# A change to a kernel

A Trainium2 kernel in Tile. Each change is traced through the code before it is run; then its result is given, and at the end why.

## The inputs

From the reference program:

~~~python
D_MODEL = 1024
BATCH = 1
SEQ = 1024
DEPTH = 1
CTX_LEN = 256
GRID_W = 64
D_MIX = D_MODEL
D_S5 = D_MIX // 2
S5_GROUP = 16
S5_GROUPS = D_S5 // S5_GROUP
S5_STATE = 64
D_GDN = D_MIX - D_S5
GDN_HEAD = 128
GDN_HEADS = D_GDN // GDN_HEAD
CHUNK = 64
CONV_K = 3
N_DIR = 2
P_IN = 2 * D_S5 + 4 * D_GDN + 2 * N_DIR * GDN_HEADS
DEEPNORM_ALPHA = (2.0 * DEPTH) ** 0.25
DEEPNORM_BETA = (8.0 * DEPTH) ** -0.25
LN_EPS = 1e-5
NORM_EPS = 1e-6
kernel_name = "hybrid_s5_gdn_prefix_dit_block"
_first_inputs = setup_inputs
_narrow_inputs = setup_inputs
~~~

The reference program's inputs, by name, type and shape:

~~~text
x: float32 [1, 1024, 1024]
c: float32 [1, 1024]
ctx: float32 [1, 256, 1024]
c_ctx: float32 [1024]
w_ada: float32 [1, 1024, 3072]
b_ada: float32 [1, 3072]
w_in: float32 [1, 1024, 3088]
s5_lambda_re: float32 [1, 2, 32, 64]
s5_lambda_im: float32 [1, 2, 32, 64]
s5_log_dt: float32 [1, 2, 32]
s5_b_re: float32 [1, 2, 32, 64, 16]
s5_b_im: float32 [1, 2, 32, 64, 16]
s5_c_re: float32 [1, 2, 32, 16, 64]
s5_c_im: float32 [1, 2, 32, 16, 64]
s5_d: float32 [1, 512]
w_glu: float32 [1, 512, 512]
b_glu: float32 [1, 512]
conv_w: float32 [1, 3, 3, 1536]
gdn_a_log: float32 [1, 2, 4]
gdn_dt_bias: float32 [1, 2, 4]
gdn_norm_w: float32 [1, 128]
w_out: float32 [1, 1024, 1024]
ln_g: float32 [1, 1024]
ln_b: float32 [1, 1024]
~~~

## The kernel

This version passes the check below. Parts that the changes do not touch are left out, as marked.

~~~python
import math
from contextlib import ExitStack
import concourse.bass as bass
import concourse.tile as tile
from concourse import mybir
from concourse.masks import make_identity
from concourse._compat import with_exitstack
F32 = mybir.dt.float32
F32R = mybir.dt.float32r
F16 = mybir.dt.float16
BF16 = mybir.dt.bfloat16
I32 = mybir.dt.int32
AF = mybir.ActivationFunctionType
ALU = mybir.AluOpType
AX = mybir.AxisListType
PSUM = bass.MemoryType.PSUM
P = 128
D = 1024
NK = D // P
LAT = 1024
CTX = 256
TOK = LAT + CTX
NG = 32
GC = 16
T8 = 8
NCH = LAT // T8
NCX = CTX // T8
NST = NCH + NCX
HEADS = 4
GW = 64
NT = TOK // P
GH = LAT // GW
MAGIC = 12582912.0
ALPHA = 2.0 ** 0.25
# ... lines 35 to 64 left out
):
    nc = tc.nc
    V, S, G, T, Q = nc.vector, nc.scalar, nc.gpsimd, nc.tensor, nc.sync
    per = ctx.enter_context(tc.tile_pool(name="per", bufs=1))
    pH, pW = ExitStack(), ExitStack()
    psA = pH.enter_context(tc.tile_pool(name="psA", bufs=4, space=PSUM))
    psW = pW.enter_context(tc.tile_pool(name="psW", bufs=2, space=PSUM, side="right"))
    def bankA(nm):
        return psA.tile([P, 512], F32, tag="acc", name=nm)
    def bankW(nm):
        return psW.tile([P, 512], F32, tag="w", name=nm)
    def bankE(nm):
        return psW.tile([P, 512], F32, tag="e", name=nm)
    def bc(ap, shape):
        return ap.to_broadcast(shape)
    ident = per.tile([P, P], F32, name="ident")
    make_identity(nc, ident)
    sel = per.tile([P, 2], F32, name="sel")
# ... lines 83 to 88 left out
    ones = per.tile([P, P], F32, name="ones")
    V.memset(ones, 1.0)
    id16 = per.tile([P, P], F16, name="id16")
    V.tensor_copy(id16, ident)
    idbf = per.tile([P, P], BF16, name="idbf")
    V.tensor_copy(idbf, ident)
    nid2k = per.tile([P, P], F16, name="nid2k")
    V.tensor_scalar(nid2k, ident, -2048.0, None, op0=ALU.mult)
    i1k = per.tile([P, P], F16, name="i1k")
    V.tensor_scalar(i1k, ident, 1024.0, None, op0=ALU.mult)
    tri = per.tile([P, 2, P], F32, name="tri")
    trir = per.tile([P, 2, P], F32R, name="trir")
    negm = per.tile([P, 2, P], BF16, name="negm")
    lvm = per.tile([P, 6, 2, 2, 64], BF16, name="lvm")
    bm2 = per.tile([P, P], F16, name="bm2")
    half = per.tile([P, 2, 7], F32, name="half")
    cond = per.tile([P, NK, 32], F32, name="cond")
    craw = per.tile([P, 2, NK], F32, name="craw")
    wba = per.tile([P, NK, 16], F32, name="wba")
    a8r = per.tile([P, NG, 2], F32, name="a8r")
    a8i = per.tile([P, NG, 2], F32, name="a8i")
    gam = per.tile([P, TOK // P, 16], F32, name="gam")
    cwt = per.tile([P, 12, 9], F32, name="cwt")
# ... lines 112 to 121 left out
    def quads(n):
        return [(i, min(4, n - i)) for i in range(0, n, 4)]
    def mm3(ps, lh, ll, rh, rl, first, last):
        T.matmul(ps, ll, rh, start=first, stop=False)
        T.matmul(ps, lh, rl, start=False, stop=False)
        return T.matmul(ps, lh, rh, start=False, stop=last)
    hp = pH.enter_context(tc.tile_pool(name="hp", bufs=1))
    pC = ExitStack()
    hc = pC.enter_context(tc.tile_pool(name="hc", bufs=1))
    wp = pW.enter_context(tc.tile_pool(name="wp", bufs=1, side="right"))
    ld = pW.enter_context(tc.tile_pool(name="ld", bufs=2, side="right"))
    cvp = pW.enter_context(tc.tile_pool(name="cvp", bufs=2, side="right"))
    pr = ExitStack()
    sp = pr.enter_context(tc.tile_pool(name="sp", bufs=1, side="right"))
    trs = sp.tile([P, 2, P], F32, tag="efv", name="trs", bufs=1)
    V.memset(tri, 1.0)
    V.memset(trs, 1.0)
    for t, i, base, cm, step in ((tri, 0, 0, -1, 1), (tri, 1, 0, 1, -1), (trs, 1, -1, -1, 1), (trs, 0, -1, 1, -1)):
# ... lines 140 to 150 left out
    def hblk(k, t0, tn):
        if t0 < LAT:
            return h_hi[k][:, t0:t0 + tn], h_lo[k][:, t0:t0 + tn]
        return c_hi[k][:, t0 - LAT:t0 - LAT + tn], c_lo[k][:, t0 - LAT:t0 - LAT + tn]
    def c5(shape, nm, tag):
        return cvp.tile(shape, F32, tag=tag, name=nm)
    def wslot(nm, dt=F32R):
        return wp.tile([P, 2048], dt, tag="w8", name=nm, bufs=2)
    def u4(nm, dt=F32, n=1024):
        return ld.tile([P, n], dt, tag="u4", name=nm, bufs=4)
    def wr4(nm):
        return ld.tile([P, 1024], F32, tag="wr", name=nm, bufs=2)
    s5 = {}
    def s5_lam():
        lnat = sp.tile([NG, 2, P], F32, name="lnat")
        dt = sp.tile([P, NG], F32, name="dt")
        for d in range(2):
            S.dma_start(lnat[:, 0, d * 64:(d + 1) * 64], lam_re[0, d])
            S.dma_start(lnat[:, 1, d * 64:(d + 1) * 64], lam_im[0, d])
            S.dma_start(dt[d * 64:(d + 1) * 64, :], log_dt[0, d:d + 1, :].to_broadcast([64, NG]))
        return lnat, dt
    def s5_lamT(lnat, dt):
        pl = bankW("pl")
        for i in range(2):
            T.transpose(pl[:, i * NG:(i + 1) * NG], lnat[:, i, :], ident[:NG, :NG])
        lam = sp.tile([P, 2, NG], F32, name="lam")
        V.tensor_copy(lam, pl[:, :2 * NG].rearrange("p (a b) -> p a b", a=2))
        s5.update(dt=dt, lam=lam, spk=sp.tile([P, 8, 336], F32, name="spk"))
    def s5_load():
        bn = []
        for i, src in enumerate((b_re, b_im)):
            for d in range(2):
                bn.append(ld.tile([NG, 1024], F32, tag="wr" if i == 0 else "u4", name=f"bn{i}{d}", bufs=4 if i else 2))
                Q.dma_start(bn[-1], src[0, d].rearrange("g p c -> g (p c)"))
        cnt = sp.tile([P, 2, 4, P], F32, tag="etc", name="cnt", bufs=2)
# ... lines 186 to 206 left out
    def s5_small():
        lr, li, dt = s5["lam"][:, 0, :], s5["lam"][:, 1, :], s5["dt"]
        ntmp = [0]
        def tmp():
            ntmp[0] += 1
            return sp.tile([P, NG], F32, tag="s5t", name=f"s5t{ntmp[0]}", bufs=14)
        def rnd(src, mul, add=0.0):
            o = tmp()
            if add:
                V.tensor_scalar(o, src, mul, add, op0=ALU.mult, op1=ALU.add)
                V.tensor_scalar(o, o, MAGIC, None, op0=ALU.add)
            else:
                V.tensor_scalar(o, src, mul, MAGIC, op0=ALU.mult, op1=ALU.add)
            V.tensor_scalar(o, o, -MAGIC, None, op0=ALU.add)
            return o
        def pexp(src):
# ... lines 223 to 228 left out
            ki = sp.tile([P, NG], I32, tag="s5i", name=f"s5i{ntmp[0]}", bufs=2)
# ... lines 230 to 241 left out
        mag = sp.tile([P, NG], F32, name="mag")
# ... lines 243 to 247 left out
        V.scalar_tensor_tensor(out=r, in0=kf, scalar=-1.5703125, in1=y, op0=ALU.mult, op1=ALU.add)
        V.scalar_tensor_tensor(out=r, in0=kf, scalar=-4.837512969970703125e-4, in1=r, op0=ALU.mult, op1=ALU.add)
        V.scalar_tensor_tensor(out=r, in0=kf, scalar=-7.54978995489188216e-8, in1=r, op0=ALU.mult, op1=ALU.add)
# ... lines 251 to 255 left out
        V.scalar_tensor_tensor(out=sn, in0=sn, scalar=-1.6666654611e-1, in1=z, op0=ALU.add, op1=ALU.mult)
        V.scalar_tensor_tensor(out=sn, in0=sn, scalar=1.0, in1=r, op0=ALU.add, op1=ALU.mult)
# ... lines 258 to 260 left out
        V.scalar_tensor_tensor(out=cs, in0=cs, scalar=4.166664568298827e-2, in1=z, op0=ALU.add, op1=ALU.mult)
        V.scalar_tensor_tensor(out=cs, in0=cs, scalar=-0.5, in1=z, op0=ALU.add, op1=ALU.mult)
        V.tensor_scalar(cs, cs, 1.0, None, op0=ALU.add)
        f4 = rnd(kf, 0.25, -0.375)
        q4 = tmp()
        V.scalar_tensor_tensor(out=q4, in0=f4, scalar=-4.0, in1=kf, op0=ALU.mult, op1=ALU.add)
        hb = rnd(q4, 0.5, -0.25)
        b0 = tmp()
        V.scalar_tensor_tensor(out=b0, in0=hb, scalar=-2.0, in1=q4, op0=ALU.mult, op1=ALU.add)
# ... lines 270 to 274 left out
        pw = sp.tile([P, 2, 9, NG], F32, name="pw")
# ... lines 276 to 282 left out
        V.tensor_tensor(t1, t1, t2, op=ALU.subtract)
# ... lines 284 to 302 left out
        V.tensor_tensor(t3, t3, t4, op=ALU.subtract)
        V.tensor_mul(wi, t3, den)
        m1 = sp.tile([P, NG, GC], F32, tag="efv", name="m1", bufs=1)
        def cmul(o0, x0, y0, n):
            yr = bc(pw[:, 0, y0:y0 + 1, :], [P, n, NG])
            yi = bc(pw[:, 1, y0:y0 + 1, :], [P, n, NG])
            xr, xi = pw[:, 0, x0:x0 + n, :], pw[:, 1, x0:x0 + n, :]
            u1 = m1.rearrange("p g c -> p (g c)")[:, :n * NG].rearrange("p (n g) -> p n g", n=n)
            V.tensor_mul(u1, xi, yi)
            V.tensor_mul(pw[:, 0, o0:o0 + n, :], xr, yr)
            V.tensor_tensor(pw[:, 0, o0:o0 + n, :], pw[:, 0, o0:o0 + n, :], u1, op=ALU.subtract)
            V.tensor_mul(u1, xi, yr)
            V.tensor_mul(pw[:, 1, o0:o0 + n, :], xr, yi)
            V.tensor_add(pw[:, 1, o0:o0 + n, :], pw[:, 1, o0:o0 + n, :], u1)
# ... lines 317 to 319 left out
        ep = sp.tile([P, 2, 8, NG], F32, name="ep")
# ... lines 321 to 331 left out
    def s5_mats():
        bn, cn, wr, wi, m1, ep, spk = (s5[n] for n in ("bn", "cn", "wr", "wi", "m1", "ep", "spk"))
        bt = sp.tile([P, 2, NG, GC], F32, tag="efc", name="bt", bufs=2)
# ... lines 335 to 352 left out
        def q4(t):
            return t.rearrange("p (q j) c -> p q j c", q=8)
# ... lines 355 to 360 left out
        V.tensor_tensor(bb[0], bb[0], mq, op=ALU.subtract)
# ... lines 362 to 365 left out
        s5.update(spk=spk, ep=ep)
    def cplx_chunk(cr, ci, pr, pi, conj, ch, tv, tg, E2):
        shp = [P, 4, 8, GC]
        cr, ci = bc(cr[:, :, None, :], shp), bc(ci[:, :, None, :], shp)
# ... lines 370 to 373 left out
        V.tensor_tensor(vr, cr, pr, op=ALU.mult)
        V.tensor_tensor(tv, ci, pi, op=ALU.mult)
        V.tensor_tensor(vr, vr, tv, op=ALU.add if conj else ALU.subtract)
# ... lines 377 to 419 left out
    def s5_inject():
        for q in range(8):
            ech = sp.tile([P, 4, 2, P], F32, tag="efc", name=f"e{q}", bufs=2)
            tv = sp.tile([P, 4, 8, GC], F32, tag="efv", name=f"e{q}v", bufs=1)
            tg = sp.tile([P, 4, 8, GC], F32, tag="efg", name=f"e{q}g", bufs=1)
# ... lines 425 to 427 left out
            et = sp.tile([P, 4, 2, P], F32, tag="etc", name=f"et{q}", bufs=2)
# ... lines 429 to 437 left out
    badd = per.tile([P, 16], F32, name="badd")
    brow = sp.tile([16, P], F32, name="brow")
# ... lines 440 to 464 left out
    def u_mm(hf, k):
        w = wu[hf, k // 2]
        for s in range(8):
            mm3(
                ups[hf][s // 2][:, (s % 2) * 256:(s % 2) * 256 + 256],
                h_hi[k][:, s:LAT:8], h_lo[k][:, s:LAT:8],
                w[:, 0, k % 2, :], w[:, 1, k % 2, :], k == 0 and s % 2 == 0, k == NK - 1 and s % 2 == 1,
            )
    pba = bankW("pba")
    for k in range(NK):
        xk = hp.tile([P, 8, P], F32, tag=f"hh{k}", name=f"xk{k}")
        xc = hc.tile([P, 2, P], F32, tag=f"ch{k}", name=f"xc{k}")
# ... lines 477 to 479 left out
        for i in range(2):
            if k < 4:
                w = hp.tile([P, NK, P], F32, tag=f"h{'hl'[i]}{4 + k}", name=f"wad{k}_{i}")
# ... lines 483 to 499 left out
        pas = ld.tile([P, 256], F32, tag="pas", name=f"pas{k}", bufs=1)
# ... lines 501 to 504 left out
        ss = ld.tile([P, 4], F32, tag="ss", name=f"ss{k}")
# ... lines 506 to 517 left out
        h_hi[k] = hp.tile([P, LAT], F32R, tag=f"hh{k}", name=f"h_hi{k}")
        V.tensor_copy(h_hi[k], raw[:, :LAT])
        h_lo[k] = hp.tile([P, LAT], F32R, tag=f"hl{k}", name=f"h_lo{k}")
        V.tensor_tensor(h_lo[k], raw[:, :LAT], h_hi[k].bitcast(F32), op=ALU.subtract)
        c_hi[k] = hc.tile([P, CTX], F32R, tag=f"ch{k}", name=f"c_hi{k}")
        V.tensor_copy(c_hi[k], raw[:, LAT:])
        c_lo[k] = hc.tile([P, CTX], F32R, tag=f"cl{k}", name=f"c_lo{k}")
# ... lines 525 to 538 left out
    def u_half(hf):
# ... lines 540 to 554 left out
        ucs = ld.tile([P, 2, 256], F32, tag="u4", name=f"ucs{hf}", bufs=4)
# ... lines 556 to 614 left out
    def recur(m0, m1):
        for m in range(m0, m1):
            prev, cur = ebuf[:, m - 1], ebuf[:, m]
            ta = rtp.tile([P, NG, 2], F32, tag="rta", name=f"rta{m}")
            tb = rtp.tile([P, NG, 2], F32, tag="rtb", name=f"rtb{m}")
            G.tensor_tensor(ta, prev, a8r, op=ALU.mult)
            G.tensor_tensor(tb, prev[:, :, ::-1], a8i, op=ALU.mult)
            G.tensor_tensor(ta, ta, cur, op=ALU.add)
            G.tensor_tensor(cur, ta, tb, op=ALU.add)
# ... lines 624 to 640 left out
    def conv_tile(typ, hd):
        t = typ * 4 + hd
        nm = "qkv"[typ] + str(hd)
# ... lines 644 to 648 left out
        for ps, t0, tn in pss:
# ... lines 650 to 694 left out
        kss = ld.tile([P, NT], F32, tag="kss", name=f"kss{hd}")
        for i0, n4 in quads(NT):
# ... lines 697 to 699 left out
            for j in range(n4):
                jk = ld.tile([P, P], F32, tag="jk", name=f"jk{hd}_{i0}_{j}", bufs=1)
# ... lines 702 to 710 left out
        kT = c5([P, NT, P], "kT" + nm, "kk")
# ... lines 712 to 717 left out
    def z_tile(grp, ct):
        nm = f"z{grp}{ct}"
        pss = proj((512 if grp == 0 else 2560) + ct * P, nm, False)
        so = c5([P, TOK], "cs" + nm, "kk")
        for ps, t0, tn in pss:
            S.activation(so[:, t0:t0 + tn], ps[:, :tn], AF.Silu)
        S.dma_start(d_z[grp, ct], so[:, :LAT])
# ... lines 725 to 727 left out
    d_y = tc.dram_tile([8, 2, P, 512], F32, name="d_y")
# ... lines 729 to 772 left out
    def split(dhi, dlo, src):
        S.activation(dhi, src, AF.Copy)
        V.tensor_tensor(dlo, src, dhi.bitcast(F32), op=ALU.subtract)
    def gate_stage():
        selb = ld.tile([P, P], F32, tag="jk", name="selb", bufs=1)
# ... lines 778 to 803 left out
    def glu_weights():
        for ct in range(4):
            wr_ = wr4(f"wgr{ct}")[:, :512].rearrange("p (k c) -> p k c", k=4)
            Q.dma_start(wr_, w_glu[0, :, ct * P:(ct + 1) * P].rearrange("(k p) c -> p k c", p=P))
            wgt = u4(f"wgt{ct}", F32R).rearrange("p (s k c) -> p s k c", s=2, k=4)
            split(wgt[:, 0], wgt[:, 1], wr_)
            wgts.append(wgt)
    def glu_stage():
        bgl = per.tile([P, 4], F32, name="bgl")
        Q.dma_start(bgl, b_glu[0].rearrange("(t p) -> p t", p=P))
        gh = [wslot(f"g_hi{h2}").rearrange("p (k f) -> p k f", k=4) for h2 in range(2)]
        gl_ = glp.tile([P, 4, LAT], F32R, name="g_lo")
# ... lines 816 to 843 left out
    def head(hd):
        for typ in (1, 2, 0):
            conv_tile(typ, hd)
# ... lines 847 to 867 left out
    gr = per.tile([P, 2, 8], F32, name="gr")
    Q.dma_start(gr[:, 0, :], a_log.rearrange("o d h -> o (d h)").to_broadcast([P, 8]))
    Q.dma_start(gr[:, 1, :], dt_bias.rearrange("o d h -> o (d h)").to_broadcast([P, 8]))
    nea = sp.tile([P, 8], F32, name="nea")
    S.activation(nea, gr[:, 0, :], AF.Exp)
    V.tensor_scalar(nea, nea, -1.0, None, op0=ALU.mult)
    def gt(nm):
        return per.tile([P, 2, NT, HEADS], F32, name=nm)
    def dview(off):
        return gam[:, :, off:off + 8].rearrange("p n (d h) -> p d n h", d=2)
    def v4(t):
        return t.rearrange("p d n h -> p d (n h)")
# ... lines 880 to 882 left out
    gtmp = ld.tile([P, 256], F32, tag="pas", name="gtmp", bufs=1)
    gtmq = ld.tile([P, P], F32, tag="jk", name="gtmq", bufs=1)
# ... lines 885 to 888 left out
        V.tensor_tensor(yb, ya, yb, op=ALU.min)
        S.activation(yb, yb, AF.Exp)
        V.tensor_scalar(yz, yb, 2.0, None, op0=ALU.add)
# ... lines 892 to 897 left out
        V.scalar_tensor_tensor(out=v4(yq), in0=v4(yq), scalar=1.0, in1=v4(yz), op0=ALU.add, op1=ALU.mult)
        V.tensor_scalar(ya, ya, 0.0, None, op0=ALU.max)
        V.scalar_tensor_tensor(out=v4(yq), in0=v4(yq), scalar=2.0, in1=v4(ya), op0=ALU.mult, op1=ALU.add)
# ... lines 901 to 913 left out
    ghi = per.tile([P, 2, NT, HEADS], F32R, name="ghi")
# ... lines 915 to 917 left out
    V.tensor_tensor(glo, gg, ghf, op=ALU.subtract)
    u_half(0)
    gx = per.tile([P, 2, 3, NT, HEADS], F32, name="gx")
# ... lines 921 to 931 left out
    grt = ld.tile([P, 256], F32, tag="pas", name="grt", bufs=1)
# ... lines 933 to 939 left out
    pidx = sp.tile([P, 1], I32, name="pidx")
    G.iota(pidx, pattern=[[0, 1]], base=0, channel_multiplier=1)
    bits = sp.tile([P, 7], I32, name="bits")
# ... lines 943 to 946 left out
    bid = sp.tile([P, 7], I32, name="bid")
    bidf = sp.tile([P, 7], F32, name="bidf")
# ... lines 949 to 951 left out
    colb = sp.tile([P, P], I32, name="colb")
    colf = sp.tile([P, P], F32, name="colf")
    G.iota(colb, pattern=[[1, 64], [0, 2]], base=0, channel_multiplier=0)
    V.tensor_copy(colf, colb)
    V.scalar_tensor_tensor(out=colf, in0=colf, scalar=bidf[:, 0:1], in1=ident, op0=ALU.is_equal, op1=ALU.subtract)
    V.tensor_scalar(bm2, colf, -1.0 / 2048, None, op0=ALU.mult)
    for l in range(1, 7):
        G.iota(colb, pattern=[[0, 2], [1, 64 >> l], [0, 1 << l]], base=0, channel_multiplier=0)
        V.tensor_copy(colf, colb)
        eq = sp.tile([P, P], F32, tag="eq", name=f"eq{l}")
# ... lines 962 to 967 left out
    phalf = per.tile([P, NT], F32, name="phalf")
    V.memset(phalf, 0.5)
    mhalf = per.tile([P, NT], F32, name="mhalf")
    V.memset(mhalf, -0.5)
    nwc = per.tile([P, 1], F32, name="nwc")
    Q.dma_start(nwc, norm_w.rearrange("o p -> p o"))
    rqs = per.tile([P, HEADS, 8], F32, name="rqs")
    pr.close()
    ep_ = ExitStack()
    epool = ep_.enter_context(tc.tile_pool(name="epool", bufs=1, side="right"))
    ebuf = epool.tile([P, NST, NG, 2], F32, name="ebuf")
    rtp = ep_.enter_context(tc.tile_pool(name="rtp", bufs=2, side="right"))
    e_stage(0)
    e_stage(1)
    TZ = (0, 0, 0, 0, 8)
    ORD = "z0 z1 z2 z3 y0 z4 y1 z5 y2 z6 w y3 z7 g"
    for hd in range(HEADS):
# ... lines 985 to 990 left out
    yp = pY.enter_context(tc.tile_pool(name="yp", bufs=4))
    def y4(nm):
        return yp.tile([P, 1024], F32, tag="y4", name=nm)
# ... lines 994 to 996 left out
    def g1():
        nonlocal gp, gt_, psT, rp
        gp = gps.enter_context(tc.tile_pool(name="gp", bufs=2))
        rp = gps.enter_context(tc.tile_pool(name="rp", bufs=1))
        gt_ = gts.enter_context(tc.tile_pool(name="gt", bufs=1))
        psT = gps.enter_context(tc.tile_pool(name="psT", bufs=1, space=PSUM))
    gp = gt_ = psT = rp = gs = None
    marks = {}
    for st in ORD.split():
        name, _, hold = st.partition(">")
        with ExitStack() as hx:
# ... lines 1008 to 1015 left out
            elif name == "g":
# ... lines 1017 to 1019 left out
                glp = pW.enter_context(tc.tile_pool(name="glp", bufs=1, side="right"))
                g1()
                glu_stage()
    ACTL = (1, 3, 5)
    QTB = 2
    PTB, QGB, WB = 6, 5, 6
    TB = dict(mg=1, dec=2, tt=2, t16=4, xz=4, mb=2, thi=4, tlo=4, r16=2, dl=2)
    def head_prep(hd):
        kT = gp.tile([P, NT, P], F32, tag="kT", name=f"kT_{hd}")
        qT = gp.tile([P, LAT], F32, tag="qT", name=f"qT_{hd}", bufs=QTB)
        Q.dma_start(kT.rearrange("p j f -> p (j f)"), d_qkv[1, hd])
        Q.dma_start(qT, d_qkv[0, hd, :, :LAT])
        return dict(kT=kT, qT=qT, rq=rqs[:, hd], zf={}, ks={}, pt={}, qg={})
    def head_prep2(hd, hs):
        kt = ge.tile([P, NT, P], F32, tag="kt", name=f"kt_{hd}", bufs=1)
        vt = gs.tile([P, NT, P], F32, tag="vt", name=f"vt_{hd}")
        Q.dma_start(kt.rearrange("p j f -> p (j f)"), d_kt[hd])
        Q.dma_start(vt.rearrange("p j f -> p (j f)"), d_qkv[2, hd])
        hs.update(kt=kt, vt=vt)
    def tbatch(hd, hs, cp, si):
        lat = cp < 4
        c0 = 2 * cp
        nm = f"{hd}_{cp}"
        kT, qT = hs["kT"], hs["qT"]
        def bank(n):
            return psT.tile([P, 512], F32, tag=f"t{si}", name=n + nm, bufs=1)
        def tl(shape, dt, tag, n):
            return gt_.tile(shape, dt, tag=tag, name=n + nm, bufs=TB[tag])
# ... lines 1048 to 1075 left out
        def pkv(o):
            return bc(pk[:, None, o:o + 256], [P, 2, 256]).rearrange("p d (c f) -> p d c f", c=2)
        V.scalar_tensor_tensor(out=tt, in0=pkv(0), scalar=2048.0, in1=dec, op0=ALU.mult, op1=ALU.mult)
# ... lines 1079 to 1081 left out
        if lat:
            pt = gp.tile([P, 2, 2, P], F32, tag="pt", name="pt" + nm, bufs=PTB)
# ... lines 1084 to 1104 left out
        def cols(v, b, hi):
            return v.rearrange("p (n two b) -> p n two b", two=2, b=b)[:, :, hi, :]
        def scat(t, b, gs, n):
            base = t
            return bass.AP(tensor=base.tensor, offset=base.offset, ap=[list(base.ap[0]), [gs + b, 2], [2 * b, n], [1, b]])
        pz = bank("pz")
        for u in range(4):
            T.matmul(pz[:, u * P:(u + 1) * P], zs[u], id16, start=True, stop=True)
        S.activation(xz[:, 0:4:2].rearrange("p d c f -> p d (c f)"), pz.rearrange("p (d f) -> p d f", d=2), AF.Copy)
        for l in range(1, 7):
# ... lines 1115 to 1117 left out
            for u in range(4):
                T.matmul(pp[:, u * 64:(u + 1) * 64], t16[:, u, :], cols(xs[u], b, u // 2), start=True, stop=True)
            V.tensor_tensor(
                scat(pad[:, 0, :], b, 256, 128 // b), pp[:, :256].rearrange("p (d n b) -> p d n b", d=2, b=b),
                lvm[:, l - 1].rearrange("p d c (n b) -> p d (c n) b", b=b), op=ALU.mult,
            )
            px = bank(f"px{l}_")
            on_act = l in ACTL
            xo = scat(xz[:, 0, 0], b, 512, 256 // b)
            if on_act:
                T.matmul(px, id16, xo, start=True, stop=False)
            for w, us in enumerate(((0, 1), (2, 3), (2, 3), (0, 1))):
                for i, u in enumerate(us):
                    o = px[:, (2 * w + i) * 64:(2 * w + i + 1) * 64]
                    if w % 2 == 0:
                        lt, rt = zs[u], cols(pad[:, u, :], b, u // 2)
                    else:
                        lt, rt = pad[:, u, :], cols(zs[u], b, 1 - u // 2)
                    T.matmul(o, lt, rt, start=not on_act, stop=not on_act or w == 3 and i == 1)
            pxv = px.rearrange("p (g n b) -> p g n b", g=2, b=b)
            if on_act:
                S.activation(xo, pxv, AF.Copy)
            else:
                V.tensor_tensor(xo, pxv, xo, op=ALU.add)
        prr = bank("pr")
        T.matmul(prr, id16, bc(nid2k[:, None, :], [P, 4, P]), start=True, stop=False)
        for u in range(4):
            T.matmul(prr[:, u * P:(u + 1) * P], thi[:, u, :], xs[u], start=False, stop=False)
        for u in range(4):
            T.matmul(prr[:, u * P:(u + 1) * P], tlo[:, u, :], xs[u], start=False, stop=(u == 3))
        r16 = tl([P, 4, P], F16, "r16", "r16")
        S.activation(r16.rearrange("p u f -> p (u f)"), prr, AF.Copy, scale=-0.5)
# ... lines 1150 to 1154 left out
        for u in range(4):
            T.matmul(
                pzz[:, u * P:(u + 1) * P], r16[:, u, :], dl[:, u, :], start=False, stop=False,
                skip_group_check=True,
            )
        for d in range(2):
# ... lines 1161 to 1164 left out
        def gqs():
            qg = gs.tile([P, 2, 2, P], F32, tag="qg", name="qg" + nm, bufs=QGB)
            for i in range(2):
                Q.dma_start(
                    qg[:, :, i, :], d_gr[c0 + i:c0 + i + 1, hd].to_broadcast([P, 2, P]),
                )
            qv = qT[:, c0 * P:(c0 + 2) * P].rearrange("p (o c f) -> p o c f", o=1, c=2)
            G.tensor_tensor(qg, qg, bc(qv, [P, 2, 2, P]), op=ALU.mult)
            hs["qg"][cp] = qg
        if lat and gs:
            gqs()
        def finish():
            if lat and cp not in hs["qg"]:
                gqs()
            kt = hs["kt"]
            zf = gs.tile([P, 2, 2, P], F32, tag="zf", name="zf" + nm, bufs=WB)
            S.activation(zf.rearrange("p d c f -> p (d c f)"), pzz, AF.Copy, scale=1.0 / 1024.0)
            ks = gs.tile([P, 2, 2, P], F32, tag="ks", name="ks" + nm, bufs=WB)
            G.tensor_tensor(
                ks, bc(kt[:, None, c0:c0 + 2, :], [P, 2, 2, P]), bc(gx[:, :, 1, c0:c0 + 2, hd, None], [P, 2, 2, P]),
                op=ALU.mult,
            )
            hs["zf"][cp], hs["ks"][cp] = zf, ks
        return finish
    def scan_head(hd, hs, hook=None):
        acc = gs.tile([P, 8, P], F32, tag="acc", name=f"acc{hd}")
        hs["acc"] = acc
        hs["oss"] = gs.tile([P, 8], F32, tag="oss", name=f"oss{hd}")
        seen = set()
        st = [None, None]
        order = [[8, 9] + list(range(8)), [9, 8] + list(range(7, -1, -1))]
        for step in range(10):
            for d in range(2):
                ch = order[d][step]
                cp, i = ch // 2, ch % 2
                nm = f"{hd}_{d}_{step}"
                s0 = st[d]
                rr = hs["vt"][:, ch, :]
                if s0 is not None:
                    p1_ = bankS("s1" + nm, f"a{d}")
                    T.matmul(p1_[:, :P], hs["kT"][:, ch, :], s0, start=True, stop=True)
                    rn = gs.tile([P, P], F32, tag="rr", name="rr" + nm, bufs=4)
                    V.scalar_tensor_tensor(
                        out=rn, in0=p1_[:, :P], scalar=ngx[:, d, ch, hd:hd + 1], in1=rr, op0=ALU.mult, op1=ALU.add,
                    )
                    rr = rn
                p2_ = bankS("s2" + nm, f"a{d}")
                T.matmul(p2_[:, :P], hs["zf"][cp][:, d, i, :], rr, start=True, stop=True)
                uu = gs.tile([P, P], F32, tag="uu", name="uu" + nm, bufs=6)
                S.activation(uu, p2_[:, :P], AF.Copy)
                if step < 9:
                    p3_ = bankS("s3" + nm, f"a{d}")
                    T.matmul(p3_[:, :P], hs["ks"][cp][:, d, i, :], uu, start=True, stop=True)
                    s1 = gs.tile([P, P], F32, tag="st", name="st" + nm, bufs=6)
                    if s0 is None:
                        V.tensor_copy(s1, p3_[:, :P])
                    else:
                        V.scalar_tensor_tensor(
                            out=s1, in0=s0, scalar=gx[:, d, 2, ch, hd:hd + 1], in1=p3_[:, :P],
                            op0=ALU.mult, op1=ALU.add,
                        )
                    st[d] = s1
                if ch < 8:
                    p4_ = bankS("s4" + nm, "o")
                    T.matmul(p4_[:, :P], hs["qg"][cp][:, d, i, :], s0, start=True, stop=False)
                    T.matmul(p4_[:, :P], hs["pt"][cp][:, d, i, :], uu, start=False, stop=True)
                    a = acc[:, ch, :]
                    if ch in seen:
                        V.tensor_tensor(a, p4_[:, :P], a, op=ALU.add)
                    else:
                        S.activation(a, p4_[:, :P], AF.Copy)
                        seen.add(ch)
            if hook:
                hook(step)
    def rms(hd, hs, sl):
        acc, oss = hs["acc"], hs["oss"]
        for i in range(*sl.indices(8)):
            jk = gs.tile([P, P], F32, tag="ojk", bufs=1, name=f"oj{hd}_{i}")
            S.activation(jk, acc[:, i, :], AF.Square, accum_out=oss[:, i:i + 1])
        n = len(range(*sl.indices(8)))
        V.scalar_tensor_tensor(
            out=oss[:, sl], in0=oss[:, sl], scalar=1.0 / P, in1=hs["rq"][:, sl], op0=ALU.mult, op1=ALU.add,
        )
        G.tensor_tensor(oss[:, sl], oss[:, sl], mhalf[:, :n], op=ALU.pow)
    def scaled_t(hd, hs, i, dst):
        on = gs.tile([P, P], F32, tag="on", name=f"on{hd}_{i}", bufs=4)
        V.tensor_scalar(on, hs["acc"][:, i, :], hs["oss"][:, i:i + 1], None, op0=ALU.mult)
        T.transpose(dst, on, ident)
    def gate_z(hd):
        zt = gs.tile([P, LAT], F32, tag="zt", name=f"zt{hd}", bufs=1)
        Q.dma_start(zt, d_z[1, hd])
        return zt
    def head_out(hd, hs):
        rms(hd, hs, slice(0, 8))
        zt = gate_z(hd)
        for h2 in range(2):
            po = bankS(f"po{hd}_{h2}", "f")
            for j in range(4):
                scaled_t(hd, hs, h2 * 4 + j, po[:, j * P:(j + 1) * P])
            zh = zt[:, h2 * 512:(h2 + 1) * 512]
            V.scalar_tensor_tensor(out=zh, in0=po, scalar=nwc, in1=zh, op0=ALU.mult, op1=ALU.mult)
        S.dma_start(d_mix[4 + hd], zt)
    def pair_out(hd, hs, zt, lo, hi):
        rms(hd, hs, slice(lo, hi + 1, hi - lo))
        po = bankS(f"po{hd}_{lo}", "f")
        for j, i in enumerate((lo, hi)):
            scaled_t(hd, hs, i, po[:, j * P:(j + 1) * P])
            zc = zt[:, i * P:(i + 1) * P]
            V.scalar_tensor_tensor(
                out=zc, in0=po[:, j * P:(j + 1) * P], scalar=nwc, in1=zc, op0=ALU.mult, op1=ALU.mult,
            )
            m7 = rp2.tile([P, 2, P], F32R, tag="m7", name=f"m7_{i}", bufs=4)
            split(m7[:, 0], m7[:, 1], zc)
            out_last(i, m7)
    wos = []
    def wo(k, part, sl):
        return wos[k // 4][:, part, k % 4, sl]
    def load_wo(g):
        gate = gp.tile([P, D], F32, tag="kT", name=f"gate{g}")
        Q.dma_start(gate, d_gate)
        for k in range(4 * g, 4 * g + 4):
            if not g:
                row = wr4(f"wor{k}")
                Q.dma_start(row, w_out[0, k * P:(k + 1) * P, :])
            for b in range(2):
                sl = slice(b * 512, (b + 1) * 512)
                if g:
                    wr_ = lp.tile([P, 512], F32, tag="m" + "hl"[b], name=f"wor{k}{b}", bufs=2)
# ... lines 1293 to 1295 left out
                (V if b else G).tensor_tensor(wr_, wr_, gate[:, sl], op=ALU.mult)
                split(wo(k, 0, sl), wo(k, 1, sl), wr_)
    yos = {}
    mixt = {}
    def half_tile(tag, nm, dt=F32):
        pool, nb_ = dict(pt=(gp, PTB), qg=(gs, QGB), ks=(gs, WB), zf=(gs, WB))[tag]
        return pool.tile([P, 512], dt, tag=tag, name=nm, bufs=nb_)
    YT = iter("pt pt ks zf qg ks zf pt ks zf qg ks zf pt ks zf".split())
    held = {}
    def load_mix(b, tk, nk):
        mh = lp.tile([P, 4, P], F32R, tag="mh", name=f"mh{tk}_{b}", bufs=2)
        ml = lp.tile([P, 4, P], F32R, tag="ml", name=f"ml{tk}_{b}", bufs=2)
        raw = ml[:, :nk].bitcast(F32)
        Q.dma_start(raw, d_mix[4 * b:4 * b + nk, :, tk * P:(tk + 1) * P].rearrange("k p t -> p k t"))
        split(mh[:, :nk], ml[:, :nk], raw)
        return mh, ml
    def part_out(tk, b):
        sl = slice(b * 512, (b + 1) * 512)
        if b == 0:
            xr = lp.tile([P, D], F32, tag="xr", name=f"xr{tk}", bufs=1)
            Q.dma_start(xr, x[0, tk * P:(tk + 1) * P, :])
            mixt[tk] = *load_mix(0, tk, 4), xr
        mh, ml, xr = mixt[tk]
        ps = bankS(f"poa{tk}_{b}", "f")
        for k in range(4):
            ins = mm3(ps, mh[:, k, :], ml[:, k, :], wo(k, 0, sl), wo(k, 1, sl), k == 0, k == 3)
        y1 = lp.tile([P, 512], F32, tag="y1", name=f"y1_{tk}_{b}", bufs=2)
        V.scalar_tensor_tensor(out=y1, in0=xr[:, sl], scalar=ALPHA, in1=ps, op0=ALU.mult, op1=ALU.add)
        S.dma_start(d_y[tk, b], y1)
    def out_first(tk, hold=False):
        mh, ml = load_mix(1, tk, 3)
        for b in range(2):
            sl = slice(b * 512, (b + 1) * 512)
            yo = yos[tk, b] = half_tile(next(YT), f"yo{tk}_{b}")
            Q.dma_start(yo, d_y[tk, b])
            ps = bankO(f"pout{tk}_{b}")
            for k in range(3):
                mm3(ps, mh[:, k, :], ml[:, k, :], wo(4 + k, 0, sl), wo(4 + k, 1, sl), k == 0, k == 2 and not hold)
            if hold:
                held[tk, b] = ps
            else:
                V.tensor_tensor(yo, ps, yo, op=ALU.add)
    def out_last(tk, m7):
        ts_ = slice(tk * P, (tk + 1) * P)
        st_ = lp.tile([P, 8], F32, tag="st_", name=f"st_{tk}", bufs=4)
        for b in range(2):
            sl = slice(b * 512, (b + 1) * 512)
            hb = held.get((tk, b))
            ps = hb if hb is not None else bankL(f"pou2{tk}_{b}")
            mm3(ps, m7[:, 0], m7[:, 1], wo(7, 0, sl), wo(7, 1, sl), hb is None, True)
            V.scalar_tensor_tensor(
                out=yos[tk, b], in0=ps, scalar=1.0, in1=yos[tk, b], op0=ALU.mult, op1=ALU.add,
                accum_out=st_[:, b:b + 1],
            )
        V.tensor_scalar(st_[:, 2:3], st_[:, 0:1], st_[:, 1:2], -1.0 / D, op0=ALU.add, op1=ALU.mult)
        xs = gp.tile([P, D], F32, tag="kT", name=f"xs{tk}")
        for b in range(2):
            S.activation(
                xs[:, b * 512:(b + 1) * 512], yos[tk, b], AF.Square, bias=st_[:, 2:3], accum_out=st_[:, 3 + b:4 + b],
            )
        V.tensor_scalar(st_[:, 5:6], st_[:, 3:4], st_[:, 4:5], 1.0 / D, op0=ALU.add, op1=ALU.mult)
        V.tensor_scalar(st_[:, 5:6], st_[:, 5:6], 1e-5, None, op0=ALU.add)
        G.tensor_tensor(st_[:, 6:7], st_[:, 5:6], mhalf[:, 0:1], op=ALU.pow)
        for b in range(2):
            sl = slice(b * 512, (b + 1) * 512)
            y = yos[tk, b]
            V.scalar_tensor_tensor(out=y, in0=y, scalar=st_[:, 2:3], in1=lngg[:, sl], op0=ALU.add, op1=ALU.mult)
            if b and tk in DVT:
                V.scalar_tensor_tensor(
                    out=y, in0=y, scalar=st_[:, 6:7], in1=lnbb[:, sl], op0=ALU.mult, op1=ALU.add,
                )
            else:
                S.activation(y, y, AF.Copy, scale=st_[:, 6:7])
                G.tensor_tensor(y, y, lnbb[:, sl], op=ALU.add)
            (S if b else Q).dma_start(out[0, ts_, sl], y)
    DVT = (1, 6, 0, 7)
    HOLD = False
    BL = lambda n, nm: bankO(nm)
    F0 = 2
    NS = 4
    CPS = (4, 0, 3, 1, 2)
    NPAD = 1
    pads = [None] * NPAD
    def mkpads(si):
        pads[si] = [gt_.tile([P, 4, P], F16, name=f"pad{si}_{l}") for l in range(6)]
        for pd_ in pads[si]:
            V.memset(pd_, 0.0)
    hs = {0: head_prep(0)}
# ... lines 1384 to 1386 left out
    wos.append(rp.tile([P, 2, 4, D], F32R, name="wo_a"))
    load_wo(0)
    pW.close()
    psS = gps.enter_context(tc.tile_pool(name="psS", bufs=1, space=PSUM, side="right"))
    gs = gps.enter_context(tc.tile_pool(name="gs", bufs=2, side="right"))
    ge = gps.enter_context(tc.tile_pool(name="ge", bufs=1, side="right"))
    lp = gps.enter_context(tc.tile_pool(name="lp", bufs=2, side="right"))
    def bankS(nm, tag):
        return psS.tile([P, 512], F32, tag=tag, name=nm)
    head_prep2(0, hs[0])
    for f in fin:
        f()
    nb = 0
    for hd in range(HEADS):
        if hd:
            hs[hd] = head_prep(hd)
            head_prep2(hd, hs[hd])
        for cp in CPS:
            if nb > 1:
                tbatch(hd, hs[hd], cp, nb % NS)()
            nb += 1
            if F0 <= nb < F0 + 16:
                part_out((nb - F0) // 2, (nb - F0) % 2)
        if hd < HEADS - 1:
            scan_head(hd, hs[hd])
            head_out(hd, hs[hd])
    gts.close()
    rp2 = rps.enter_context(tc.tile_pool(name="rp2", bufs=1))
    wos.append(rp2.tile([P, 2, 4, D], F32R, name="wo_b"))
    load_wo(1)
    nO = [0]
    def bankO(nm):
        nO[0] += 1
        return psT.tile([P, 512], F32, tag=f"t{nO[0] % 4}", name=nm, bufs=1)
    nL = [0]
    def bankL(nm):
        nL[0] += 1
        return BL(nL[0], nm)
    lngg = gs.tile([P, D], F32, tag="vt", name="lngg")
    lnbb = lp.tile([P, D], F32, tag="xr", name="lnbb", bufs=1)
    Q.dma_start(lngg, ln_g.to_broadcast([P, D]))
    Q.dma_start(lnbb, ln_b.to_broadcast([P, D]))
    h3 = hs[HEADS - 1]
    z3 = gate_z(HEADS - 1)
    def tail(step):
        if step == 4:
            for tk in (3, 4, 2, 5):
                out_first(tk)
        if step == 6:
            pair_out(HEADS - 1, h3, z3, 3, 4)
            for tk in (1, 6):
                out_first(tk)
        if step == 7:
            pair_out(HEADS - 1, h3, z3, 2, 5)
            for tk in (0, 7):
                out_first(tk, HOLD)
        if step == 8:
            pair_out(HEADS - 1, h3, z3, 1, 6)
        if step == 9:
            pair_out(HEADS - 1, h3, z3, 0, 7)
    scan_head(HEADS - 1, h3, tail)
# ... lines 1448 to 1451 left out
_INS = ['x', 'c', 'ctx', 'c_ctx', 'w_ada', 'b_ada', 'w_in', 's5_lambda_re', 's5_lambda_im', 's5_log_dt',
        's5_b_re', 's5_b_im', 's5_c_re', 's5_c_im', 's5_d', 'w_glu', 'b_glu', 'conv_w', 'gdn_a_log',
        'gdn_dt_bias', 'gdn_norm_w', 'w_out', 'ln_g', 'ln_b']
_OUTS = [((1, LAT, D), 'float32')]
def kernel(**inputs):
# ... lines 1457 to 1460 left out
    from concourse.bass_utils import run_bass_kernel_spmd as _run
    nc = _bacc.Bacc("TRN2", target_bir_lowering=False, num_devices=1)
    arrays, args = {}, []
    for name in _INS:
        a = _np.ascontiguousarray(inputs[name])
        arrays[f"in_{name}_dram"] = a
        args.append(nc.dram_tensor(f"in_{name}_dram", a.shape, _mybir.dt.from_np(a.dtype), kind="ExternalInput").ap())
    for i, (shape, dtype) in enumerate(_OUTS):
        dt = _mybir.dt.from_np(_np.dtype(dtype))
        args.append(nc.dram_tensor(f"out_{i}_dram", shape, dt, kind="ExternalOutput").ap())
# ... lines 1471 to 1476 left out
~~~

## The check

Each version is built for the chip and then run in the instruction-level simulator with its race detector on. The run must end, and the outputs must be finite and agree with the reference within bounds. A version can fail by a data race, a semaphore race, a deadlock, NaN or inf, wrong values, a read of memory that it has not written, or a refusal by the build. The simulator fills memory that was never written with NaN and refuses most reads of bytes that still belong to an earlier tile. Tile gives a tile its slot at its first write; tiles of one tag take their slots in the order in which the code first writes them, while other ready work may be reordered; a deadlock over slots is found when the kernel is built.

## Change 1, to the kernel above

~~~diff
--- before.py
+++ after.py
@@ -1133,7 +1133,9 @@
                         lt, rt = zs[u], cols(pad[:, u, :], b, u // 2)
                     else:
                         lt, rt = pad[:, u, :], cols(zs[u], b, 1 - u // 2)
-                    T.matmul(o, lt, rt, start=not on_act, stop=not on_act or w == 3 and i == 1)
+                    ins = T.matmul(o, lt, rt, start=not on_act, stop=not on_act or w == 3 and i == 1)
+            if gs:
+                fill(ins, RT)
             pxv = px.rearrange("p (g n b) -> p g n b", g=2, b=b)
             if on_act:
                 S.activation(xo, pxv, AF.Copy)
@@ -1186,7 +1188,7 @@
             )
             hs["zf"][cp], hs["ks"][cp] = zf, ks
         return finish
-    def scan_head(hd, hs, hook=None):
+    def scan_head(hd, hs, rate=0.0):
         acc = gs.tile([P, 8, P], F32, tag="acc", name=f"acc{hd}")
         hs["acc"] = acc
         hs["oss"] = gs.tile([P, 8], F32, tag="oss", name=f"oss{hd}")
@@ -1202,19 +1204,25 @@
                 rr = hs["vt"][:, ch, :]
                 if s0 is not None:
                     p1_ = bankS("s1" + nm, f"a{d}")
-                    T.matmul(p1_[:, :P], hs["kT"][:, ch, :], s0, start=True, stop=True)
+                    ins = T.matmul(p1_[:, :P], hs["kT"][:, ch, :], s0, start=True, stop=True)
+                    if d:
+                        fill(ins, rate)
                     rn = gs.tile([P, P], F32, tag="rr", name="rr" + nm, bufs=4)
                     V.scalar_tensor_tensor(
                         out=rn, in0=p1_[:, :P], scalar=ngx[:, d, ch, hd:hd + 1], in1=rr, op0=ALU.mult, op1=ALU.add,
                     )
                     rr = rn
                 p2_ = bankS("s2" + nm, f"a{d}")
-                T.matmul(p2_[:, :P], hs["zf"][cp][:, d, i, :], rr, start=True, stop=True)
+                ins = T.matmul(p2_[:, :P], hs["zf"][cp][:, d, i, :], rr, start=True, stop=True)
+                if d:
+                    fill(ins, rate)
                 uu = gs.tile([P, P], F32, tag="uu", name="uu" + nm, bufs=6)
                 S.activation(uu, p2_[:, :P], AF.Copy)
                 if step < 9:
                     p3_ = bankS("s3" + nm, f"a{d}")
-                    T.matmul(p3_[:, :P], hs["ks"][cp][:, d, i, :], uu, start=True, stop=True)
+                    ins = T.matmul(p3_[:, :P], hs["ks"][cp][:, d, i, :], uu, start=True, stop=True)
+                    if d:
+                        fill(ins, rate)
                     s1 = gs.tile([P, P], F32, tag="st", name="st" + nm, bufs=6)
                     if s0 is None:
                         V.tensor_copy(s1, p3_[:, :P])
@@ -1227,15 +1235,13 @@
                 if ch < 8:
                     p4_ = bankS("s4" + nm, "o")
                     T.matmul(p4_[:, :P], hs["qg"][cp][:, d, i, :], s0, start=True, stop=False)
-                    T.matmul(p4_[:, :P], hs["pt"][cp][:, d, i, :], uu, start=False, stop=True)
+                    ins = T.matmul(p4_[:, :P], hs["pt"][cp][:, d, i, :], uu, start=False, stop=True)
                     a = acc[:, ch, :]
                     if ch in seen:
                         V.tensor_tensor(a, p4_[:, :P], a, op=ALU.add)
                     else:
                         S.activation(a, p4_[:, :P], AF.Copy)
                         seen.add(ch)
-            if hook:
-                hook(step)
     def rms(hd, hs, sl):
         acc, oss = hs["acc"], hs["oss"]
         for i in range(*sl.indices(8)):
@@ -1275,7 +1281,7 @@
             )
             m7 = rp2.tile([P, 2, P], F32R, tag="m7", name=f"m7_{i}", bufs=4)
             split(m7[:, 0], m7[:, 1], zc)
-            out_last(i, m7)
+            out_tile(i, m7)
     wos = []
     def wo(k, part, sl):
         return wos[k // 4][:, part, k % 4, sl]
@@ -1301,7 +1307,6 @@
         pool, nb_ = dict(pt=(gp, PTB), qg=(gs, QGB), ks=(gs, WB), zf=(gs, WB))[tag]
         return pool.tile([P, 512], dt, tag=tag, name=nm, bufs=nb_)
     YT = iter("pt pt ks zf qg ks zf pt ks zf qg ks zf pt ks zf".split())
-    held = {}
     def load_mix(b, tk, nk):
         mh = lp.tile([P, 4, P], F32R, tag="mh", name=f"mh{tk}_{b}", bufs=2)
         ml = lp.tile([P, 4, P], F32R, tag="ml", name=f"ml{tk}_{b}", bufs=2)
@@ -1309,20 +1314,33 @@
         Q.dma_start(raw, d_mix[4 * b:4 * b + nk, :, tk * P:(tk + 1) * P].rearrange("k p t -> p k t"))
         split(mh[:, :nk], ml[:, :nk], raw)
         return mh, ml
-    def part_out(tk, b):
-        sl = slice(b * 512, (b + 1) * 512)
-        if b == 0:
+    def part_out():
+        for tk in range(8):
             xr = lp.tile([P, D], F32, tag="xr", name=f"xr{tk}", bufs=1)
             Q.dma_start(xr, x[0, tk * P:(tk + 1) * P, :])
-            mixt[tk] = *load_mix(0, tk, 4), xr
-        mh, ml, xr = mixt[tk]
-        ps = bankS(f"poa{tk}_{b}", "f")
-        for k in range(4):
-            ins = mm3(ps, mh[:, k, :], ml[:, k, :], wo(k, 0, sl), wo(k, 1, sl), k == 0, k == 3)
-        y1 = lp.tile([P, 512], F32, tag="y1", name=f"y1_{tk}_{b}", bufs=2)
-        V.scalar_tensor_tensor(out=y1, in0=xr[:, sl], scalar=ALPHA, in1=ps, op0=ALU.mult, op1=ALU.add)
-        S.dma_start(d_y[tk, b], y1)
-    def out_first(tk, hold=False):
+            mh, ml = load_mix(0, tk, 4)
+            for b in range(2):
+                sl = slice(b * 512, (b + 1) * 512)
+                ps = bankS(f"poa{tk}_{b}", "f")
+                for k in range(4):
+                    mm3(ps, mh[:, k, :], ml[:, k, :], wo(k, 0, sl), wo(k, 1, sl), k == 0, k == 3)
+                    if k < 3:
+                        yield
+                y1 = lp.tile([P, 512], F32, tag="y1", name=f"y1_{tk}_{b}", bufs=2)
+                V.scalar_tensor_tensor(out=y1, in0=xr[:, sl], scalar=ALPHA, in1=ps, op0=ALU.mult, op1=ALU.add)
+                S.dma_start(d_y[tk, b], y1)
+                yield
+    filler = part_out()
+    fl = [0.0]
+    def fill(ins, rate):
+        fl[0] += rate
+        while fl[0] >= 1.0:
+            fl[0] -= 1.0
+            with tc.issue_after(ins.ins):
+                next(filler, None)
+    def out_tile(tk, m7):
+        ts_ = slice(tk * P, (tk + 1) * P)
+        st_ = lp.tile([P, 8], F32, tag="st_", name=f"st_{tk}", bufs=4)
         mh, ml = load_mix(1, tk, 3)
         for b in range(2):
             sl = slice(b * 512, (b + 1) * 512)
@@ -1330,22 +1348,10 @@
             Q.dma_start(yo, d_y[tk, b])
             ps = bankO(f"pout{tk}_{b}")
             for k in range(3):
-                mm3(ps, mh[:, k, :], ml[:, k, :], wo(4 + k, 0, sl), wo(4 + k, 1, sl), k == 0, k == 2 and not hold)
-            if hold:
-                held[tk, b] = ps
-            else:
-                V.tensor_tensor(yo, ps, yo, op=ALU.add)
-    def out_last(tk, m7):
-        ts_ = slice(tk * P, (tk + 1) * P)
-        st_ = lp.tile([P, 8], F32, tag="st_", name=f"st_{tk}", bufs=4)
-        for b in range(2):
-            sl = slice(b * 512, (b + 1) * 512)
-            hb = held.get((tk, b))
-            ps = hb if hb is not None else bankL(f"pou2{tk}_{b}")
-            mm3(ps, m7[:, 0], m7[:, 1], wo(7, 0, sl), wo(7, 1, sl), hb is None, True)
+                mm3(ps, mh[:, k, :], ml[:, k, :], wo(4 + k, 0, sl), wo(4 + k, 1, sl), k == 0, False)
+            mm3(ps, m7[:, 0], m7[:, 1], wo(7, 0, sl), wo(7, 1, sl), False, True)
             V.scalar_tensor_tensor(
-                out=yos[tk, b], in0=ps, scalar=1.0, in1=yos[tk, b], op0=ALU.mult, op1=ALU.add,
-                accum_out=st_[:, b:b + 1],
+                out=yo, in0=ps, scalar=1.0, in1=yo, op0=ALU.mult, op1=ALU.add, accum_out=st_[:, b:b + 1],
             )
         V.tensor_scalar(st_[:, 2:3], st_[:, 0:1], st_[:, 1:2], -1.0 / D, op0=ALU.add, op1=ALU.mult)
         xs = gp.tile([P, D], F32, tag="kT", name=f"xs{tk}")
@@ -1369,9 +1375,7 @@
                 G.tensor_tensor(y, y, lnbb[:, sl], op=ALU.add)
             (S if b else Q).dma_start(out[0, ts_, sl], y)
     DVT = (1, 6, 0, 7)
-    HOLD = False
-    BL = lambda n, nm: bankO(nm)
-    F0 = 2
+    RT, RS = 0.45, 1.0
     NS = 4
     CPS = (4, 0, 3, 1, 2)
     NPAD = 1
@@ -1405,8 +1409,6 @@
             if nb > 1:
                 tbatch(hd, hs[hd], cp, nb % NS)()
             nb += 1
-            if F0 <= nb < F0 + 16:
-                part_out((nb - F0) // 2, (nb - F0) % 2)
         if hd < HEADS - 1:
             scan_head(hd, hs[hd])
             head_out(hd, hs[hd])
@@ -1418,33 +1420,17 @@
     def bankO(nm):
         nO[0] += 1
         return psT.tile([P, 512], F32, tag=f"t{nO[0] % 4}", name=nm, bufs=1)
-    nL = [0]
-    def bankL(nm):
-        nL[0] += 1
-        return BL(nL[0], nm)
     lngg = gs.tile([P, D], F32, tag="vt", name="lngg")
-    lnbb = lp.tile([P, D], F32, tag="xr", name="lnbb", bufs=1)
+    lnbb = rp2.tile([P, D], F32, name="lnbb")
     Q.dma_start(lngg, ln_g.to_broadcast([P, D]))
     Q.dma_start(lnbb, ln_b.to_broadcast([P, D]))
     h3 = hs[HEADS - 1]
     z3 = gate_z(HEADS - 1)
-    def tail(step):
-        if step == 4:
-            for tk in (3, 4, 2, 5):
-                out_first(tk)
-        if step == 6:
-            pair_out(HEADS - 1, h3, z3, 3, 4)
-            for tk in (1, 6):
-                out_first(tk)
-        if step == 7:
-            pair_out(HEADS - 1, h3, z3, 2, 5)
-            for tk in (0, 7):
-                out_first(tk, HOLD)
-        if step == 8:
-            pair_out(HEADS - 1, h3, z3, 1, 6)
-        if step == 9:
-            pair_out(HEADS - 1, h3, z3, 0, 7)
-    scan_head(HEADS - 1, h3, tail)
+    scan_head(HEADS - 1, h3, RS)
+    for _ in filler:
+        pass
+    for pair in ((3, 4), (2, 5), (1, 6), (0, 7)):
+        pair_out(HEADS - 1, h3, z3, *pair)
     if dbg:
         dbg(locals())
     rps.close()
~~~

### Trace

**Step 1. Hunks in order.**
- `tbatch`: the px matmul result is kept as `ins`, and `fill(ins, RT)` runs after each level `l` when `gs` is set.
- `scan_head`: `hook` becomes `rate`. `fill` is called after p1, p2 and p3 for `d == 1`. The hook call is gone.
- `pair_out`: calls `out_tile` in place of `out_last`.
- `held` is removed.
- `part_out`: becomes a generator over tk 0..7 and b 0..1. It uses `lp` tags xr, mh, ml and y1, PSUM tag "f" (one buffer) and DRAM `d_y`.
- `fill`: accumulates rate and advances the generator inside `tc.issue_after(ins.ins)`.
- `out_tile`: merges `out_first` and `out_last`, with one psT bank per half.
- `HOLD`, `BL`, `F0` and `bankL` go. `RT, RS = 0.45, 1.0` arrive.
- `lnbb` moves from `lp` tag xr to `rp2`.
- The tail: scan, drain the filler, then four pairs.

**Step 2. Names at call time.** `fill`, `RT` and `filler` are locals assigned before the tbatches of the final loop. The two earlier tbatches run with `gs` None, so `if gs:` skips them. Inside `scat`, `gs` is a parameter of that function only and does not shadow the test. `bankS` is defined before the first `next`, and `bankO` before `pair_out`. No remaining printed line uses `bankL`, `held` or `out_last`. All bound.

**Step 3. Counting advances.** Each generator group (tk, b) takes four advances, so 8·2·4 = 64 in all.
- Head 0 has three batches with `gs` (nb 2, 3, 4): 18 · 0.45 = 8.1, so 8 advances and two whole groups.
- Head 1 adds 13.5, total 21.6, so 21: group 5 (tk 2, b 1) is open after k = 0.
- Head 2 brings the total to 35.1, so 35: group 8 (tk 4, b 0) is open after k = 2.
- Head 3 brings it to 48.6, so 48: tk 0..5 are whole.
- The last scan adds 9 + 10 + 9 = 28 at rate 1.0, and 48 + 28 exceeds 64. `next(filler, None)` absorbs the excess.

The other scans pass rate 0.0, and the remainder below 1 does not trigger the loop.

**Step 4. Does the open "f" bank deadlock with head_out?** At `head_out(1)`, `po1_0` asks for tag "f" while `poa2_1` holds the only slot. Three more mm3 calls must come before its release. They are traced in head 2's first batch (cp 4): the remainder 0.6 becomes 1.05 at l = 1, 1.4 at l = 4 and 1.3 at l = 6, three advances. So `po1_0` waits for matmuls that come later in the code, and those carry edges to px matmuls of `tbatch(2, 4)`.

A cycle would need that tbatch to wait for `head_out(1)`. Its printed inputs are `kT_2` (two slots, so it needs head 0's readers finished), `qT_2` (two slots), and psT and gt tiles reused from earlier batches. `kt_2` takes the slot of `kt_1`, read by tbatch(1). None waits for po, zt or on. Lines 1048 to 1075 are left out and settle nothing here. First writes on tag "f" keep code order: poa2_1, po1_0, po1_1, poa3_0. The later poa3_0 waits for head_out(1), which then has everything it needs. Ready work of head 2 may move ahead of the blocked transposes, so the chain runs forward: tbatch, filler, head_out.

Head 2 is similar: poa4_0 lacks only k = 3. At head 3's start the remainder is 0.1, then 0.55 and 1.0 (or just below it by rounding); at the latest l = 3 supplies it, in `tbatch(3, 4)`. This is the same acyclic shape.

**Step 5. Does issue_after add a back edge?** The edge goes from the filler's TensorE instructions to a px, p1, p2 or p3 matmul already traced. Those matmuls never depend on filler results, so the edges point backwards only. The filler's DMAs and Vector work keep their data dependencies.

**Step 6. Is the suspended accumulation corrupted?** The Trainium skill's PSUM page says a `first_mm` clears the bits of its whole bank over the quadrants written. While poa2_1 is open, other matmuls with `start=True` write tags t0..t3, a0, a1 and o, which are separate padded banks. The next "f" tile comes only after release. The partial sum stands.

**Step 7. Shared lp tags.** `load_wo(1)` takes tags mh and ml with two buffers. It is traced at 48 advances, when mh5 and ml5 have had their last matmul traced and tk 6 has not begun. Its four tiles per tag end in `split`, then mh6 follows. No slot is held across it. As for xr: in the old place `lnbb` would have taken the slot between xr5 and xr6 and kept it to the end; in `rp2` that cannot happen.

**Step 8. Space for lnbb.** It adds 4 KiB per partition to `rp2`: wo_b 32 KiB, m7 4 · 1 KiB, lnbb 4 KiB, so 40 KiB. `gts.close()` comes first. The visible gt tiles include pads 6 KiB and t16 4 · 1 KiB. xz (probably 2 KiB a buffer), thi, tlo, r16, dl, dec, tt, mg and mb add tens of KiB, with shapes partly left out. The total cannot be formed, and no overflow shows.

**Step 9. out_tile arithmetic.** Per half: k = 0 starts, k = 0..2 do not stop, then the m7 mm3 has start False and stop True, in one bank of 512 fp32. `yo` holds `d_y`, and one Vector op adds ps and accumulates into `st_`. That is one PSUM input and one SBUF input. The old sum was (ps + yo) + ps2; this one is the same up to rounding. All `d_y` halves are written by the filler, which is exhausted before the first pair is traced.

**Step 10. Slots in the tail.** tk runs 3, 4, 2, 5, 1, 6, 0, 7, taking all 16 entries of `YT`. The tags pt, ks, zf and qg are needed at most five times each. Their earlier holders end with the scan. m7 and `st_` have four buffers; each is used up in its own out_tile. kT has two slots: gate1 takes kT_2's, xs3 waits for kT_3 or the gate, both finished by then. po stays open across `out_tile(3)`, which uses only t banks, so no cycle.

**Step 11. Scan without hook.** Each chunk of acc is read by `rms` after the p4 results that go into it, since pairs are traced after the whole scan. The removed hook took no wait with it that Tile does not derive from tiles.

**Step 12. Weighing.** The riskiest access is `po1_0` on tag "f" behind the suspended `poa2_1`. It is closed by the three advances in `tbatch(2, 4)`, whose printed inputs do not need `head_out(1)`. What remains is unseen space in `rp2` and the scheduler's freedom to pass the blocked transposes. The forecast is that the version passes, with a deadlock as the main rival.

Verdict before the run: it passes the check (chance of passing: 72 in 100).

### Result

The version passed the check.

## Why change 1 passed

A near version deadlocked:

~~~text
DeadlockException: Deadlock detected!
Tile xr6_10850 (needed by I-10851, InstDMACopy from kernel.py::1320) is waiting for a slot of tag 'xr' of pool 'lp' (bufs=1); all of that tag's slots are held by lnbb_10833.
Tile ml3_1_11222 (needed by I-11223, InstDMACopy from kernel.py::1314) is waiting for a slot of tag 'ml' of pool 'lp' (bufs=2); all of that tag's slots are held by ml6_0_10853, ml7_0_10972.
Tile poa6_1_10901 (needed by I-10902, InstMatmult from kernel.py::125) is waiting for a slot of tag 'f' of pool 'psS' (bufs=1); all of that tag's slots are held by poa6_0_10857.
[cut]
~~~

From that version to this one:

~~~diff
--- before.py
+++ after.py
@@ -1422,5 +1422,5 @@
         return psT.tile([P, 512], F32, tag=f"t{nO[0] % 4}", name=nm, bufs=1)
     lngg = gs.tile([P, D], F32, tag="vt", name="lngg")
-    lnbb = lp.tile([P, D], F32, tag="xr", name="lnbb", bufs=1)
+    lnbb = rp2.tile([P, D], F32, name="lnbb")
     Q.dma_start(lngg, ln_g.to_broadcast([P, D]))
     Q.dma_start(lnbb, ln_b.to_broadcast([P, D]))
~~~

The riskiest spot is the single `xr` slot of `lp`. At `RT` 0.45, 48 of the filler's 64 advances are traced before the last scan, so tiles 0 to 5 are done and `xr6` is not yet requested when `lnbb` is created.

In the near version `lnbb` took that slot (`tag="xr"`, `bufs=1`), and the message says it held it against `xr6`. The rest closes the cycle:
- `poa6_0` is freed by the Vector op that reads `xr6`; `poa6_1` waits for it on tag `f`.
- `ml6_0` and `ml7_0` wait for the later matmuls of tiles 6 and 7.
- `ml3_1`, the operand of `out_tile(3)`, needs one of their slots.
- `lnbb` is read by `G.tensor_tensor(y, y, lnbb[:, sl], op=ALU.add)` for every tile, so it cannot be released first.

The line `lnbb = rp2.tile([P, D], F32, name="lnbb")` gives `lnbb` its own storage, and the `xr` sequence ends with `xr7`. In the kernel before the change, `part_out` had been called for all 16 halves (nb 2 to 17) before `lnbb` was created, so nothing queued behind it.

That same-tag tiles are first written in code order, and take their slots then, is stated in the check's text; that they wait while a holder keeps the slot is shown by the message.

On a chip. No chip run of this version is shown, and a pass in the simulator leaves that open.

The trace in hindsight. Step 7 decided it: `lnbb` "would have taken the slot between xr5 and xr6 and kept it to the end", which is the first wait in the near version's message. The counts 8, 21, 35, 48 and 28 recount correctly. Step 12 ranks `po1_0` behind `poa2_1` as the riskiest access; the near version's run showed the risk in the `xr` slot, already closed in step 7. Step 8's buffer sizes, step 2's earlier batches and step 4's batch inputs lean on left-out lines; the pass settles the space doubt and the head-boundary deadlock doubt for the build.

To carry over. When work is moved into a generator advanced at a fractional rate, count how far it has got at each later tile request. A long-lived tile placed in a one-buffer tag that the unfinished generator still needs closes a cycle if its readers depend on the rest of that work.
